# A change to a kernel

A Trainium2 kernel in raw Bass. Each change is traced through the code before it is run; then its result is given, and at the end why.

## The inputs

From the reference program:

~~~python
D_MODEL = 1024
BATCH = 1
SEQ = 2048
DEPTH = 2
CHUNK = 64
HEAD_DIM = 64
RMS_EPS = 1e-6
ATTN_SCALE = HEAD_DIM ** -0.5
A_HEADS = 4
A_V_DIM = 2 * HEAD_DIM
A_QK = A_HEADS * 2 * HEAD_DIM
A_WIDTH = A_HEADS * A_V_DIM
A_Q_BLOCK = 128
B_HEADS = 8
B_KV_HEADS = 2
B_GROUP = B_HEADS // B_KV_HEADS
B_WIDTH = B_HEADS * HEAD_DIM
B_KV = B_KV_HEADS * HEAD_DIM
WINDOW = 128
WINDOW_CHUNKS = WINDOW // CHUNK
T5_BUCKETS = 32
T5_MAX_DIST = 128
C_HEADS = 16
C_WIDTH = C_HEADS * HEAD_DIM
C_LEFT_CHUNKS = 8
C_BAND = (C_LEFT_CHUNKS + 1) * CHUNK
C_REL_CLIP = 128
EVEN_SIZES = (A_QK, A_QK, A_WIDTH, A_WIDTH, B_WIDTH, B_KV, B_KV, B_WIDTH)
EVEN_IN = 2 * A_QK + 2 * A_WIDTH + 2 * B_WIDTH + 2 * B_KV
EVEN_OUT = A_WIDTH + B_WIDTH
ODD_IN = 4 * C_WIDTH
N_EVEN = (DEPTH + 1) // 2
N_ODD = DEPTH // 2
kernel_name = 'chunk_causal_hybrid_diffattn_swa_chunkattn'
_drawn_inputs = setup_inputs
def setup_inputs(seed: int = 0) -> dict:
    key = jax.random.key(seed)
    ks = jax.random.split(key, 12)
    def nrm(k, shape, scale):
        return jax.random.normal(k, shape, jnp.float32) * scale
    return {
        'x': nrm(ks[0], (BATCH, SEQ, D_MODEL), 1.0),
        'norm_g': 1.0 + nrm(ks[1], (DEPTH, D_MODEL), 0.02),
        'final_g': 1.0 + nrm(ks[2], (D_MODEL,), 0.02),
        't5_table': nrm(ks[3], (T5_BUCKETS, A_HEADS + B_HEADS), 0.2),
        'w_in_even': nrm(ks[4], (N_EVEN, D_MODEL, EVEN_IN), D_MODEL ** -0.5),
        'w_out_even': nrm(ks[5], (N_EVEN, EVEN_OUT, D_MODEL), EVEN_OUT ** -0.5),
        'lam_params': nrm(ks[6], (N_EVEN, 4, HEAD_DIM), 0.1),
        'subln_g': 1.0 + nrm(ks[7], (N_EVEN, A_V_DIM), 0.02),
        'sinks': nrm(ks[8], (N_EVEN, B_HEADS), 0.5),
        'w_in_odd': nrm(ks[9], (N_ODD, D_MODEL, ODD_IN), D_MODEL ** -0.5),
        'w_out_odd': nrm(ks[10], (N_ODD, C_WIDTH, D_MODEL), C_WIDTH ** -0.5),
        'c_rel_bias': nrm(ks[11], (N_ODD, C_HEADS, 2 * C_REL_CLIP + 1), 0.2),
    }
def setup_inputs(seed=0):
    import zlib
    import numpy as np
    out = dict(_drawn_inputs(seed))
    spreads = {}
    factors = {'norm_g': 4.019, 'final_g': 7.758, 'subln_g': 8.0, 'sinks': 64.0, 'c_rel_bias': 7.612}
    for name, (base, spread) in spreads.items():
        noise = np.random.default_rng([zlib.crc32(name.encode()), seed]).standard_normal(out[name].shape)
        drawn = base * np.exp(spread * noise) if base else spread * noise
        out[name] = jnp.asarray(drawn.astype(out[name].dtype))
    for name, factor in factors.items():
        out[name] = (out[name] * factor).astype(out[name].dtype)
    return out
~~~

## The kernel

This version passes the check below. Parts that the changes do not touch are left out, as marked.

~~~python
from contextlib import ExitStack
import concourse.bass as bass
from concourse import mybir
F32 = mybir.dt.float32
F32R = mybir.dt.float32r
ALU = mybir.AluOpType
ACT = mybir.ActivationFunctionType
AX = mybir.AxisListType
P = 128
SEQ, D = 2048, 1024
KC = D // P
TILES = SEQ // P
BLK = 512
NBLK = SEQ // BLK
TPB = BLK // P
HD = 64
EPS = 1e-6
SCALE = HD ** -0.5
A_HEADS, B_HEADS, B_GROUP, C_HEADS = 4, 8, 4, 16
# ... lines 20 to 25 left out
REL = 383
# ... lines 27 to 51 left out
class Stage:
    def __init__(self, nc, ctx, name, before=None):
        self.nc, self.ctx, self.name, self.before = nc, ctx, name, before
# ... lines 55 to 58 left out
    def sb(self, name, shape, dt=F32):
        return self.ctx.enter_context(self.nc.sbuf_tensor(f"{self.name}_{name}", shape, dt))
    def ps(self, name, shape):
        return self.ctx.enter_context(self.nc.psum_tensor(f"{self.name}_{name}", shape, F32))
# ... lines 63 to 67 left out
def project(nc, before, name, keep, x_dram, g_dram, w_dram, w_loaded, blocks, slabs, scr, held, ahead, src=None, ready=None):
    with ExitStack() as ctx:
        st = Stage(nc, ctx, name, before)
        norm = g_dram is not None
        HK, HT = KC // 2, BLK
        PASSES = SEQ // (2 * HT)
# ... lines 74 to 88 left out
        XS = 4
# ... lines 90 to 125 left out
        N = len(slabs)
        G = PASSES * N
        PAIRS = TPB
        PREP = TILES // PASSES if norm else 0
        QUADS = ((0, 0), (1, 1), (1, 0), (0, 1))
# ... lines 131 to 136 left out
        LAST, NEXT = N - 1, N
# ... lines 138 to 148 left out
        def arrived(eng, b):
# ... lines 150 to 155 left out
            slot = b[1] % XS if isinstance(b, tuple) else slot_of(b)
# ... lines 157 to 197 left out
        def block_of(n):
            e, quad = divmod(n, 4)
            p, s = divmod(e, N)
            rows, cols = QUADS[quad]
# ... lines 202 to 225 left out
        def _(pool):
# ... lines 227 to 319 left out
            for e in range(2, G):
# ... lines 321 to 324 left out
            for sem in stored_a + stored_b:
                pool.wait_ge(sem, 16 * 2 * (N + ahead.BLOCKS))
            for free, load in ahead.loads():
                pool.wait_ge(mm_done, 7 * (G - 1) + free)
                load(pool)
            ahead.set_bias(pool)
        @block.sync
        def _(sp):
            def load_tile(b):
                if b >= 2 * PAIRS:
# ... lines 335 to 340 stand in the diff
                for q in (PAIRS + 2, PAIRS + 3):
                    half = halves_of(q)[("a11", "a12", "a21", "a22").index(place)]
                    at = HK * P if place in ("a12", "a22") else 0
                    if place == "a22":
                        if norm:
# ... lines 346 to 373 left out
            def spread_row(r):
# ... lines 375 to 377 left out
                rows = bass.AP(tensor=one.tensor, offset=one.offset, ap=[[REL, heads], [0, P], [1, REL]])
                sp.dma_start(scr[("skew_a", "skew_b", "skew_c")[r]][:, :, 0:REL], rows).then_inc(rows_spread, 16)
            def store(n):
                (kind, factor, dest, at), first = block_of(n)
                buf, halves = n % 2, (stored_a[n % 2], stored_b[n % 2])
                if kind == "qk":
                    sp.wait_ge(act_done, n + 1)
                    sp.dma_start(qh[at:at + P, first:first + HT], hi_out[:, buf, :].bitcast(F32)).then_inc(stored_a[buf], 16)
                    sp.wait_ge(dve_done, seconds[n + 1])
                    sp.dma_start(ql[at:at + P, first:first + HT], lo_out[:, buf, :].bitcast(F32)).then_inc(stored_b[buf], 16)
                elif kind == "gate":
                    sp.wait_ge(dve_done, seconds[n + 1])
                    if n >= FINAL:
                        sp.dma_start(gt[at:at + P, first:first + HT], final_place(n)).then_inc(ahead.gates_stored, 16)
                        return
                    for part, sem in enumerate(halves):
                        lo = part * HT // 2
                        sp.dma_start(gt[at:at + P, first + lo:first + lo + HT // 2], hi_out[:, buf, lo:lo + HT // 2].bitcast(F32)).then_inc(sem, 16)
                else:
                    sp.wait_ge(act_done, n + 1)
                    values = hi_out[:, buf, :].bitcast(F32).rearrange("p (t c) -> p t c", c=P)
                    for part, sem in enumerate(halves):
                        if dest == "v0_a":
                            token = first + part * 2 * P
                            sp.dma_start(scr[dest][token:token + 2 * P, at:at + P].rearrange("(t p) c -> p t c", p=P),
                                         values[:, 2 * part:2 * part + 2, :]).then_inc(sem, 16)
                        else:
                            sp.dma_start(scr[dest][at // HD + part][:, first // P:first // P + TPB, :],
                                         values[:, :, part * HD:(part + 1) * HD]).then_inc(sem, 16)
# ... lines 407 to 411 left out
            for e in range(G):
# ... lines 413 to 422 left out
                for n in range(4 * e, 4 * e + 4):
# ... lines 424 to 426 left out
                    if n >= FINAL:
                        ahead.between(sp, n - FINAL, lambda free: sp.wait_ge(mm_done, 7 * (G - 1) + free))
# ... lines 429 to 434 left out
            for sem in stored_a + stored_b:
                sp.wait_ge(sem, 16 * 2 * (G - 1))
# ... lines 437 to 602 left out
        def _(dve):
# ... lines 604 to 745 left out
            if norm:
# ... lines 747 to 751 left out
                low_head(A11)
            else:
# ... lines 754 to 759 stand in the diff
            dve.wait_ge(mm_done, 2)
            dve.wait_ge(copied, 1)
# ... lines 762 to 871 left out
        def _(pe):
# ... lines 873 to 891 left out
            def turn_early(o):
# ... lines 893 to 897 left out
                if o == S2:
                    pe.wait_ge(taken, 6 * LAST)
                if o in (S1, A12, S3, A22):
                    pe.wait_ge(split, turn_at(PAIRS + 1, {S1: A11, A12: S2, S3: S1, A22: A12}[o]) + 1)
                if o == S4:
                    pe.wait_ge(taken, 6 * LAST + 3)
# ... lines 904 to 969 left out
            for e in range(1, G):
# ... lines 971 to 973 left out
                if e == LAST:
                    turn_early(A11)
                for k in range(1, 5):
                    product(e, k)
                    if e == LAST:
# ... lines 979 to 982 left out
                if e == LAST:
# ... lines 984 to 988 left out
                if e == LAST:
                    turn_early(S4)
                if kinds[4 * e + 2] == "v":
# ... lines 992 to 999 stand in the diff
    GATES = 16 * 4
# ... lines 1001 to 1006 stand in the diff
    def load(self, eng, part, row, rows, slots, n, loaded):
        cols = slice(n * BLK, (n + 1) * BLK)
        source = self.scr[part][row:row + 2 * HD, cols].rearrange("(m p) t -> p m t", p=HD)
        eng.dma_start(self.low[rows, slots, cols].bitcast(F32), source).then_inc(loaded, 16)
    def set_bias(self, pool):
        pool.wait_ge(self.bias_loaded, 16)
        self.nc.gpsimd.memset(self.bias[0:HD, NEAR - HD:NEAR], MASKED).then_inc(self.bias_set, 1)
        pool.wait_ge(self.bias_set, 1)
    def keys(self, eng):
        self.keys_of(eng, 0, self.loaded)
# ... lines 1017 to 1028 stand in the diff
        m, s = divmod(slot - 2, 2)
        rows, cols, row = (slice(0, HD), slice(HD, P)), slice(n * BLK, (n + 1) * BLK), m * HD
        for x, part in enumerate(("qh", "ql")):
# ... lines 1032 to 1039 stand in the diff
    BLOCKS = 2 * C_HEADS * HD // SLAB
    GATES = 16 * 4
    FAR, SET = 3 * P, 3
    def __init__(self, nc, ctx, scr, whole):
        self.nc, self.scr, self.whole = nc, scr, whole
        self.place = ctx.enter_context(nc.sbuf_tensor("ahead_place", [P, 3 * D], F32))
        self.bias = self.place[:, 0:4 * (self.FAR + NEAR)].rearrange("p (h j) -> p h j", h=4)
        self.bias_loaded, self.bias_set = (ctx.enter_context(nc.semaphore(f"ahead_{x}")) for x in ("bias_loaded", "bias_set"))
        self.loaded, self.rest_loaded, self.gates_stored = (ctx.enter_context(nc.semaphore(f"band_{x}")) for x in ("ahead", "rest", "gates_stored"))
    def load_bias(self, pool):
        pool.dma_start(self.bias[:, :, self.FAR:self.FAR + NEAR], skewed(self.scr["skew_c"], 0, 4)).then_inc(self.bias_loaded, 16)
    def set_bias(self, pool):
# ... lines 1052 to 1055 left out
        pool.wait_ge(self.bias_loaded, 16)
        nc.gpsimd.memset(bias[0:HD, :, self.FAR + NEAR - HD:self.FAR + NEAR], MASKED).then_inc(self.bias_set, 1)
        pool.wait_ge(self.bias_set, self.SET)
    def one(self, eng, slot, cols, loaded):
        row = C_W * (slot // 2)
        eng.dma_start(self.whole[:, slot, cols].bitcast(F32), self.scr[("qh", "ql")[slot % 2]][row:row + P, cols]).then_inc(loaded, 16)
    def first(self, slot):
        return lambda eng: self.one(eng, slot, slice(0, self.COLS), self.loaded)
    def rest(self, eng):
        for slot in range(4):
            self.one(eng, slot, slice(self.COLS, SEQ), self.rest_loaded)
    def loads(self):
        return [(1, self.load_bias)] + [(slot + 1, self.first(slot)) for slot in range(4)]
    def between(self, sp, n, products):
        if n == 0:
            products(4)
            self.rest(sp)
def skewed(rows, first, heads):
    one = rows[first:first + 1, 0:1, P - 1:P]
    return bass.AP(tensor=one.tensor, offset=one.offset, ap=[[ROW - 1, P], [P * ROW, heads], [1, NEAR]])
# ... lines 1076 to 1081 stand in the diff
        k_sb = [[of[m] for m in range(2)] for of in held]
        q_sb = [[[of[2 + 2 * m + s] for s in range(2)] for m in range(2)] for of in held]
        v_sb = [of[:, :].rearrange("p (t c) -> p t c", c=P) for of in (after.v_flat, own_v)]
        PART = 2 * BLK
        bias_z = st.sb("bias", [P, NEAR + A_HEADS * PART])
        zeros = bias_z[:, 0:PART]
        bias = bias_z[:, NEAR:NEAR + A_HEADS * PART].rearrange("p (h j) -> p h j", h=A_HEADS)
        prob = [[st.sb(f"prob{m}{b}", [P, SEQ]) for b in range(3 - m)] for m in range(2)]
# ... lines 1090 to 1096 stand in the diff
        row_sum = st.sb("row_sum", [P, 2, 2])
        inv_sum = st.sb("inv_sum", [P, 8, 2])
        ratio = st.sb("ratio", [P, 1])
# ... lines 1100 to 1102 left out
        turned = st.ps("turned", [P, 2, BLK])
        o_ps = [st.ps(f"o{i}", [P, P]) for i in range(2)]
        head_loaded = [st.sems(f"head_loaded{b}_", NBLK) for b in range(2)]
        bias_loaded, mask_set, chain = (st.sem(x) for x in ("bias_loaded", "mask_set", "chain"))
        qk_done, moved, exp_done, diff_done, turned_done, prob_t_done, pv_done, out_done, sq_done = (
            st.sem(x) for x in ("qk_done", "moved", "exp_done", "diff_done", "turned_done", "prob_t_done", "pv_done", "out_done", "sq_done"))
        out_turned, out_left = (st.sem(x) for x in ("out_turned", "out_left"))
        stored = st.sems("stored", 2)
# ... lines 1111 to 1116 stand in the diff
            for m in range(2):
                n = i + 1
# ... lines 1119 to 1125 left out
        for g, (h, i) in enumerate(steps):
# ... lines 1127 to 1133 left out
        block = ctx.enter_context(nc.Block())
        def load_map(eng, h, m, n):
            cols = slice(n * BLK, (n + 1) * BLK)
            b, loaded = h % 2, head_loaded[h % 2][n]
            q_at = (2 * h + m) * HD
            k_at = A_W + q_at
            for part_, at, other in ((scr["qh"], 0, HD), (scr["ql"], HD, 0)):
                eng.dma_start(k_sb[b][m][at:at + HD, cols].bitcast(F32), part_[k_at:k_at + HD, cols]).then_inc(loaded, 16)
                eng.dma_start(q_sb[b][m][0][at:at + HD, cols].bitcast(F32), part_[q_at:q_at + HD, cols]).then_inc(loaded, 16)
                eng.dma_start(q_sb[b][m][1][other:other + HD, cols].bitcast(F32), part_[q_at:q_at + HD, cols]).then_inc(loaded, 16)
        @block.sync
        def _(sp):
            def load(h):
                b = h % 2
                for n in range(NBLK):
                    cols = slice(n * BLK, (n + 1) * BLK)
                    if h == 0 and n == 0:
                        continue
# ... lines 1152 to 1157 stand in the diff
            load(1)
# ... lines 1159 to 1165 stand in the diff
                if r == NBLK - 1 and h + 2 == A_HEADS:
                    sp.wait_ge(pv_done, TILES * (h + 1))
# ... lines 1168 to 1174 stand in the diff
            nc.gpsimd.memset(bias[:, 0, PART - TPB * P:PART - NEAR], 0.0).then_inc(mask_set, 1)
            nc.gpsimd.memset(bias_z[:, 0:NEAR], 0.0).then_inc(mask_set, 1)
            nc.gpsimd.memset(bias[:, 0, 0:PART - TPB * P], 0.0).then_inc(mask_set, 1)
            nc.gpsimd.memset(bias[:, 1:A_HEADS, 0:PART - NEAR], 0.0).then_inc(mask_set, 1)
            pool.wait_ge(bias_loaded, 16)
# ... lines 1180 to 1183 left out
            pool.wait_ge(ahead.gates_stored, ahead.GATES)
            after.fill_bias(pool)
        @block.tensor
        def _(pe):
            def qk(g, m, x):
# ... lines 1189 to 1191 left out
                if g == 0 and m == 0 and x == 0:
                    pe.wait_ge(ahead.loaded, ahead.LOADED)
                elif m == 0 and x == 0 and i % TPB == 0:
# ... lines 1195 to 1200 stand in the diff
                for first in range(0, tiles, TPB):
                    some = min(TPB, tiles - first)
# ... lines 1203 to 1208 left out
            def by_halves(source, t, cols):
                for r in range(2):
                    rows = slice(r * HD, (r + 1) * HD)
                    last = nc.tensor.transpose(turned[:, r, t * HD:(t + 1) * HD], source[rows, cols], keep["ident"][rows, rows])
# ... lines 1213 to 1218 left out
            def transposes(g, k):
# ... lines 1220 to 1224 left out
                for t in range(tiles):
                    last = by_halves(prob[0][g % 3], t, slice((at + t) * P, (at + t + 1) * P))
# ... lines 1227 to 1317 left out
        def _(act):
# ... lines 1319 to 1332 left out
            def out_leaves(n):
                act.wait_ge(out_turned, n + 1)
                if n >= 2:
                    act.wait_ge(stored[n % 2], 16 * (n // 2))
# ... lines 1337 to 1344 left out
            act.dma_start(v_sb[0][:, 0:TPB, :], scr["v0_a"][0:BLK, 0:P].rearrange("(t p) c -> p t c", p=P)).then_inc(head_loaded[0][0], 16)
            for g in range(G + 5):
                if 2 <= g < G + 2:
                    leave(g - 2, 0)
                if g < G:
                    exponentials(g, 0)
                if g == 0:
                    act.dma_start(bias[:, 1:A_HEADS, PART - NEAR:PART], skewed(scr["skew_a"], 1, A_HEADS - 1)).then_inc(bias_loaded, 16)
                if 2 <= g < G + 2:
# ... lines 1354 to 1356 left out
                if g < G:
                    exponentials(g, 1)
                if 4 <= g < G + 4:
                    squares(g - 4)
        return st
class SmallReady:
    def __init__(self, nc, ctx, keep, scr, share):
        self.nc, self.keep, self.scr, self.share = nc, keep, scr, share
# ... lines 1365 to 1372 stand in the diff
            for at in (0, HD):
                row = 3 * A_W + b * HD
                sp.dma_start(self.share[4 * b + 2 + x][at:at + HD, :].bitcast(F32), part[row:row + HD, :]).then_inc(loaded, 16)
    def load(self, sp):
        self.load_keys(sp, 0, self.loaded)
        for b in range(2):
            for x, part in enumerate((self.scr["qh"], self.scr["ql"])):
                row = 2 * A_W + b * P
                sp.dma_start(self.share[4 * b + x].bitcast(F32), part[row:row + P, :]).then_inc(self.loaded, 16)
        sp.dma_start(self.v_sb, self.scr["v0_b"].rearrange("h p t d -> p h t d")).then_inc(self.loaded, 16)
    def load_more(self, sp):
        self.load_keys(sp, 1, self.keys_loaded)
    def fill_bias(self, pool):
        nc, bias, masked = self.nc, self.bias, self.masked
        pool.dma_start(bias[:, :, 0:NEAR], skewed(self.scr["skew_b"], 0, B_HEADS)).then_inc(self.bias_loaded, 16)
        pool.wait_ge(self.bias_loaded, 16)
        nc.gpsimd.memset(bias[0:HD, :, NEAR - HD:NEAR], MASKED).then_inc(masked, 1)
        pool.wait_ge(masked, 1)
        nc.gpsimd.memset(bias[0:HD, :, 0:HD], MASKED).then_inc(masked, 1)
        pool.wait_ge(masked, 2)
        nc.gpsimd.memset(bias[HD:P, :, 0:P], MASKED).then_inc(masked, 1)
        pool.wait_ge(masked, 3)
class SecondReady:
    def __init__(self, nc, ctx, w_dram, w_loaded):
# ... lines 1397 to 1402 stand in the diff
            sp.dma_start(self.x[:, b, :], tiles[t]).then_inc(self.x_loaded[b], 16)
    def load_weights(self, pool):
        pool.dma_start(self.w[:, :].rearrange("p (c n) -> p c n", c=KC), self.w_v[:, :, 0:SLAB]).then_inc(self.w_loaded, 16)
class OutputReady:
    def __init__(self, nc, ctx, name, scr, heads, blocks):
        def sb(what, shape):
            return ctx.enter_context(nc.sbuf_tensor(f"{name}_{what}", shape, F32, side="right"))
        self.nc, self.heads, self.earlier = nc, heads, KC - heads // 2
        self.o, self.g = ([blocks[2 * b + x].bitcast(F32).rearrange("p a (c t) -> p (a c) t", t=BLK) for b in range(2)] for x in (0, 1))
        self.wide = sb("wide", [P, 2, KC, P])
        self.sums, self.inv_sums = sb("sums", [P, heads, TILES]), sb("inv_sums", [P, heads, TILES])
        self.mean, self.root = (sb("mean", [P, self.earlier, TILES]), sb("root", [P, self.earlier, TILES])) if self.earlier else (None, None)
        self.inverted, self.widened, self.chained = (ctx.enter_context(nc.semaphore(f"{name}_{x}")) for x in ("inverted", "widened", "chained"))
        self.AHEAD, self.links = 2, [0]
        self.tile_loaded = [ctx.enter_context(nc.semaphore(f"{name}_tile_loaded{i}")) for i in range(TPB)]
        self.stored = [ctx.enter_context(nc.semaphore(f"{name}_stored{i}")) for i in range(TILES // TPB)]
        self.ot, self.gt = (scr[x].rearrange("(c p) t -> p c t", p=P) for x in ("ot", "gt"))
    def load(self, sp):
        for i in range(TPB):
            for buf, part in ((self.o[0], self.ot), (self.g[0], self.gt)):
# ... lines 1423 to 1439 left out
def band_attn(nc, before, name, keep, scr, heads, back, q_row, k_row, v_dram, skew, o_row, w_dram, w_loaded, w_hi, w_lo, post, share, ahead):
    with ExitStack() as ctx:
        st = Stage(nc, ctx, name, before)
        q_sb = [[share[4 * b + x] for x in range(2)] for b in range(2)]
        k_sb = [[share[4 * b + 2 + x] for x in range(2)] for b in range(2)]
        o_out = st.sb("o_out", [P, 2, BLK])
        W_PART = P
        w_raw = st.sb("w_raw", [P, KC, W_PART])
# ... lines 1448 to 1461 left out
        HALF = SEQ // HALVES
# ... lines 1463 to 1466 left out
        bias_loaded = st.sems("bias_loaded", 2)
        bias_set = st.sem("bias_set")
        qk_done, max_done, exp_done, pv_done, o_done = (
            st.sem(x) for x in ("qk_done", "max_done", "exp_done", "pv_done", "o_done"))
        pair_turned, far_begun, main_copied, far_copied = (st.sem(x) for x in ("pair_turned", "far_begun", "main_copied", "far_copied"))
        stored = post.stored
        w_hi_done, w_lo_done = (st.sem(x) for x in ("w_hi_done", "w_lo_done"))
        w_v = w_dram.rearrange("(c p) n -> p c n", p=P)
        HP = heads // 2
        PAIRS = HP * TILES
        GROUP = 4
        STORES = TILES // GROUP
# ... lines 1479 to 1489 left out
        def first_values(eng, n):
            tiles = slice(FIRST[n][0] // P, FIRST[n][1] // P)
            eng.dma_start(v_sb[:, 0, :, tiles, :], values(0, tiles)).then_inc(first_loaded[n], 16)
        def load_qk(eng, hp, n):
            b, cols, loaded = hp % 2, slice(n * HALF, (n + 1) * HALF), pair_loaded[hp % 2][n]
            for x, part in enumerate((scr["qh"], scr["ql"])):
                eng.dma_start(q_sb[b][x][:, cols].bitcast(F32), part[q_row + hp * P:q_row + (hp + 1) * P, cols]).then_inc(loaded, 16)
                eng.dma_start(k_sb[b][x][:, cols].bitcast(F32), part[k_row + hp * P:k_row + (hp + 1) * P, cols]).then_inc(loaded, 16)
        def load_v(eng, hp, n):
            tiles = slice(n * HALF // P, (n + 1) * HALF // P)
            eng.dma_start(v_sb[:, hp % 2, :, tiles, :], values(hp, tiles)).then_inc(v_loaded[hp % 2][n], 16)
        @block.sync
        def _(sp):
# ... lines 1503 to 1507 left out
            def store(hp, r):
                n = STORES * hp + r
                sp.wait_ge(o_done, n + 1)
                rows = slice(o_row + hp * P, o_row + (hp + 1) * P)
                sp.dma_start(scr["ot"][rows, r * BLK:(r + 1) * BLK], o_out[:, n % 2, :]).then_inc(stored[r], 16)
# ... lines 1513 to 1528 left out
        def _(pool):
            def load_bias(hp):
# ... lines 1531 to 1560 left out
        def _(pe):
            def qk(s):
# ... lines 1563 to 1576 left out
                for lo, hi, tile in cuts:
                    for n, (x, y) in enumerate(((0, 0), (0, 1), (1, 0))):
                        for half in range(2):
                            rows = slice(half * HD, (half + 1) * HD)
# ... lines 1581 to 1583 left out
            def transposes(s):
# ... lines 1585 to 1592 left out
                for n in range(len(upper)):
# ... lines 1594 to 1597 left out
                    for part, (a, t) in enumerate((upper[n], lower[n])):
                        rows = slice(part * HD, (part + 1) * HD)
# ... lines 1600 to 1604 left out
            def pv(s):
# ... lines 1606 to 1609 left out
                if s % GROUP == 0 and s >= GROUP:
                    pe.wait_ge(o_done, s // GROUP)
# ... lines 1612 to 1633 left out
        def _(dve):
            def maximum(s, half):
                hp, i = divmod(s, TILES)
                j, n = (2 * s + half) % 4, width(s) * P
                if s == 0 and half == 0:
                    dve.wait_ge(ahead.bias_set, ahead.SET)
# ... lines 1640 to 1665 left out
        def _(act):
# ... lines 1667 to 1673 left out
            def output_leaves(n):
                act.wait_ge(pv_done, (n + 1) * GROUP)
                if n == 0:
                    act.wait_ge(ahead.gates_stored, ahead.GATES)
                if n >= 2:
                    act.wait_ge(stored[(n - 2) % STORES], 16 * ((n - 2) // STORES + 1))
                nc.scalar.activation(o_out[:, n % 2, :], o_ps[:, :], ACT.Copy).then_inc(o_done, 1)
# ... lines 1681 to 1695 left out
def small_attn(nc, before, keep, scr, w_dram, w_loaded, w_hi, w_lo, post, share, ready, ssq, rms):
    with ExitStack() as ctx:
        st = Stage(nc, ctx, "b", before)
        q_sb = [[share[4 * b + x] for x in range(2)] for b in range(2)]
# ... lines 1700 to 1713 stand in the diff
        HALVES = 2
        HALF = SEQ // HALVES
        pair_loaded = [st.sems(f"pair_loaded{b}_", HALVES) for b in range(2)]
        qk_done, max_done, exp_done, turned_done, copied, pv_done, o_done = (
            st.sem(x) for x in ("qk_done", "max_done", "exp_done", "turned_done", "copied", "pv_done", "o_done"))
# ... lines 1719 to 1721 left out
        stored = post.stored
        w_v = w_dram.rearrange("(c p) n -> p c n", p=P)
        HP = B_HEADS // 2
        PER = TILES // TWO
        N = HP * PER
        STORES = TILES // TPB
# ... lines 1728 to 1737 left out
        block = ctx.enter_context(nc.Block())
        def load_q(eng, hp, n):
            b, cols = hp % 2, slice(n * HALF, (n + 1) * HALF)
# ... lines 1741 to 1755 stand in the diff
                            load_q(sp, hp + 1, half)
# ... lines 1757 to 1762 stand in the diff
            st.clear_before(pool)
            def weights(n):
                cols = slice(n * W_PART, (n + 1) * W_PART)
                if n >= 1:
                    pool.wait_ge(w_lo_done, n)
                pool.dma_start(w_raw[:, :, :], w_v[:, :, cols]).then_inc(w_loaded, 16)
                pool.wait_ge(w_loaded, 16 + 16 * n)
# ... lines 1770 to 1775 stand in the diff
            pool.wait_ge(post.inverted, 1)
            post.widen(0, rms)
        @block.tensor
        def _(pe):
            def qk(n):
                hp = n // PER
                b, kb = hp % 2, k_set(hp)
                if n == 0:
                    pe.wait_ge(ready.loaded, ready.LOADED)
                if hp >= 2 and n % PER % (PER // HALVES) == 0:
                    pe.wait_ge(pair_loaded[b][n % PER // (PER // HALVES)], 16 * LOADS * (hp // 2))
                if n == 2 * PER:
                    pe.wait_ge(ready.keys_loaded, ready.KEYS_LOADED)
                if n >= 2:
                    pe.wait_ge(max_done, 2 * TWO * (n - 1))
                for j, i in tiles_of(n):
                    w = width(i)
                    to = slice(j * NEAR + (2 - w) * P, (j + 1) * NEAR)
                    for step, (x, y) in enumerate(((0, 0), (0, 1), (1, 0))):
                        for half in range(2):
                            rows = slice(half * HD, (half + 1) * HD)
                            last = nc.tensor.matmul(logits[n % 2][half][:, to], q_sb[b][x][rows, i * P:(i + 1) * P],
                                                    k_sb[kb][y][rows, (i - w + 1) * P:(i + 1) * P], start=step == 0, stop=step == 2)
                last.then_inc(qk_done, 1)
            def transposes(n):
                if n >= 1:
                    pe.wait_ge(copied, copies[n])
                for j, i in tiles_of(n):
                    for a in range(2):
                        pe.wait_ge(exp_done, 2 * TWO * n + 2 * j + a + 1)
                        for t in range(width(i)):
                            at = (4 * j + 2 * t + a) * HD
                            for part in range(2):
                                rows = slice(part * HD, (part + 1) * HD)
                                last = nc.tensor.transpose(turned[:, part, at:at + HD], prob[rows, n % 2, j, a, t * P:(t + 1) * P], keep["ident"][rows, rows])
                last.then_inc(turned_done, 1)
            def pv(n):
                hp = n // PER
                pe.wait_ge(copied, copies[n + 1])
                if n % 2 == 0 and n >= 4:
                    pe.wait_ge(o_done, n // 2 - 1)
# ... lines 1817 to 1832 left out
        def _(dve):
# ... lines 1834 to 1865 left out
            post.invert(dve, slice(0, post.AHEAD), rms, post.links)
        @block.scalar
        def _(act):
# ... lines 1869 to 1876 left out
            def output_leaves(g):
                act.wait_ge(pv_done, 2 * (g + 1))
                hp, r = divmod(g, STORES)
# ... lines 1880 to 1885 stand in the diff
                if n == N:
                    act.wait_ge(sink_less, 1)
# ... lines 1888 to 1893 left out
def output(nc, before, name, keep, scr, x_dram, w_hi, w_lo, y_dram, norm_dram, gain_dram, post, rms=None, after=None):
    with ExitStack() as ctx:
        st = Stage(nc, ctx, name, before)
        o_sb, g_sb = post.o, post.g
        y_sb = st.sb("y", [P, 2, D])
# ... lines 1899 to 1906 stand in the diff
        spread = st.ps("spread", [P, 2, 2, KC * HD])
        spread_done, scaled = (st.sem(x) for x in ("spread_done", "scaled"))
        gain_loaded = st.sem("gain_loaded")
        blk_loaded, x_loaded, y_stored, n_stored = (st.sems(x, 2) for x in ("blk_loaded", "x_loaded", "y_stored", "n_stored"))
        mixed, hi_done, lo_done, mm_done, y_done = (st.sem(x) for x in ("mixed", "hi_done", "lo_done", "mm_done", "y_done"))
        sq_done, mean_done, root_done, inv_done, normed = (st.sem(x) for x in ("sq_done", "mean_done", "root_done", "inv_done", "normed"))
        ot = scr["ot"].rearrange("(c p) t -> p c t", p=P)
        gt = scr["gt"].rearrange("(c p) t -> p c t", p=P)
        x_v, y_v, n_v = (None if d is None else d.rearrange("(t p) d -> t p d", p=P) for d in (x_dram, y_dram, norm_dram))
        HALVES = ((0, KC // 2), (KC // 2, KC))
        def pieces(t):
            return HALVES if t == 0 else ((0, KC),)
        def after_tile(t):
            return t + 2
        block = ctx.enter_context(nc.Block())
        @block.gpsimd
        def _(pool):
# ... lines 1924 to 1926 left out
            if after is not None:
                after.load_weights(pool)
# ... lines 1929 to 1933 left out
        def _(sp):
            def load_block(b):
# ... lines 1936 to 1938 left out
                sp.wait_ge(post.stored[b], 16 * (post.heads // 2))
                for buf, part in ((o_sb, ot), (g_sb, gt)):
                    sp.dma_start(buf[b % 2][:, :, :], part[:, :, b * BLK:(b + 1) * BLK]).then_inc(blk_loaded[b % 2], 16)
# ... lines 1942 to 1948 left out
            for t in range(TILES):
# ... lines 1950 to 1954 left out
                    load_block(t // TPB + 1)
                if y_v is not None:
# ... lines 1957 to 1967 stand in the diff
            def high(t):
                if t >= 2:
                    act.wait_ge(mm_done, 2 * (t - 1))
                for n, (lo, hi) in enumerate(pieces(t)):
                    act.wait_ge(mixed, n + 1 if t == 0 else after_tile(t))
                    nc.scalar.activation(m_hi[:, t % 2, lo:hi, :], mix[:, lo:hi, :], ACT.Copy).then_inc(hi_done, 1)
            high(0)
            for t in range(TILES):
# ... lines 1976 to 1980 left out
                nc.scalar.activation(n_sb[:, t % 2, :], y_sb[:, t % 2, :], ACT.Square, accum_out=ssq[:, t:t + 1]).then_inc(sq_done, 1)
# ... lines 1982 to 1984 left out
        def _(dve):
# ... lines 1986 to 1990 left out
            def split(t):
# ... lines 1992 to 2004 left out
                def mixture(n):
                    lo, hi = pieces(t)[n]
                    dve.wait_ge(scaled, first + n)
                    nc.vector.tensor_tensor(mix[:, lo:hi, :], o_sb[b % 2][:, lo:hi, tokens], gated[:, lo:hi, :], ALU.mult).then_inc(mixed, 1)
                def low(n):
                    lo, hi = pieces(t)[n]
                    dve.wait_ge(hi_done, first + n)
                    nc.vector.tensor_tensor(m_lo[:, t % 2, lo:hi, :], mix[:, lo:hi, :], m_hi[:, t % 2, lo:hi, :].bitcast(F32), ALU.subtract).then_inc(lo_done, 1)
# ... lines 2013 to 2023 left out
            for t in range(TILES):
# ... lines 2025 to 2027 left out
                if t == 0:
                    for sem in post.stored:
                        dve.wait_ge(sem, 16 * (post.heads // 2))
                if t >= 2:
                    if y_v is not None:
                        dve.wait_ge(y_stored[t % 2], 16 * (t // 2))
                    dve.wait_ge(n_stored[t % 2], 16 * (t // 2))
# ... lines 2035 to 2047 left out
        def _(pe):
            def spreads(t):
# ... lines 2050 to 2052 left out
                for c in range(KC):
                    for r in range(2):
                        rows = slice(r * HD, (r + 1) * HD)
# ... lines 2056 to 2079 left out
A_W = A_HEADS * 2 * HD
# ... lines 2081 to 2085 left out
def trunk(nc, src, out):
    scr = {name: nc.dram_tensor(f"scr_{name}", shape, dt, kind="Internal").ap() for name, shape, dt in (
# ... lines 2088 to 2091 left out
    with ExitStack() as ctx:
# ... lines 2093 to 2096 left out
        def out_weights(where, name):
            return [where.enter_context(nc.sbuf_tensor(f"{name}_{part}", [P, KC, D], F32R, side="right")) for part in ("hi", "lo")]
# ... lines 2099 to 2147 left out
~~~

## The check

Each version is built for the chip and then run in the instruction-level simulator with its race detector on. The run must end, and the outputs must be finite and agree with the reference within bounds. A version can fail by a data race, a semaphore race, a deadlock, NaN or inf, wrong values, a read of memory that it has not written, or a refusal by the build. The simulator fills memory that was never written with NaN and refuses most reads of bytes that still belong to an earlier tile. The race detector takes semaphore waits and drains, with what follows from them, as order. Queue order serves between TensorE's matmuls and transposes, except in the row-tile case below; on another engine it does not order a compute instruction's write after an earlier compute instruction's read, whatever the distance. It also counts as data races, when nothing orders them, two engines on one PSUM bank and 32-partition quadrant, reads included; two matmuls from different row tiles of one tiling mode into one bank and quadrant; and two Pool instructions in which different Q7 cores both read or both write the same 16 partitions, the cores being counted from each operand's start partition. A wait on an engine's compute instruction covers its earlier compute instructions. Most reads of SBUF or PSUM bytes last written under another tensor's name are refused, padding included.

## Change 1, to the kernel above

~~~diff
--- before.py
+++ after.py
@@ -335,6 +335,8 @@
                     sp.wait_ge(x_turned, 7 * PAIRS)
                     if norm:
                         sp.wait_ge(xn_stored, 16 * PREP)
+                    else:
+                        sp.wait_ge(ready.last_stored, 16)
                 sem = lent_loaded if b in LENT else laid_loaded if b in LAID else x_loaded[slot_of(b)]
                 sp.dma_start(tile_at(b), (x_v if b < 2 * PAIRS else xn_v)[tile_of(b)]).then_inc(sem, 16)
             def load_halves(place, o):
@@ -754,6 +756,8 @@
                 for q in range(PAIRS):
                     first_sum_of(q)
                     low(q, A11)
+            if not norm:
+                dve.wait_ge(ready.last_stored, 16)
             low_head(S2)
             low_head(S1)
             x, y, z, w = acc[0:4]
@@ -992,8 +996,9 @@
                     turn_values(4 * e + 2)
         return st
 class FirstAhead:
-    LOADED = 16 * 10
-    MORE_LOADED = 16 * 10
+    LOADED = 16 * 8
+    MORE_LOADED = 16 * 6
+    LAST_LOADED, REST_LOADED = 16 * 2, 16 * 4
     SPARED_BLOCKS = 2
     BLOCKS = 0
     SPARED = 16 * 12
@@ -1001,6 +1006,7 @@
     def __init__(self, nc, ctx, where, scr, low):
         self.scr, self.low = scr, low
         self.nc = nc
+        self.last_loaded, self.rest_loaded = (ctx.enter_context(nc.semaphore(f"first_{x}")) for x in ("last", "rest"))
         self.bias = where.enter_context(nc.sbuf_tensor("first_bias", [P, NEAR], F32))
         self.loaded, self.more_loaded, self.gates_stored, self.bias_loaded, self.bias_set = (
             ctx.enter_context(nc.semaphore(f"first_{x}")) for x in ("ahead", "more", "gates_stored", "bias_loaded", "bias_set"))
@@ -1017,12 +1023,15 @@
     def keys_of(self, eng, n, loaded):
         for part, rows in (("qh", slice(0, HD)), ("ql", slice(HD, P))):
             self.load(eng, part, A_W, rows, slice(0, 2), n, loaded)
+    def more_keys(self, eng):
+        self.keys_of(eng, 1, self.more_loaded)
     def between(self, sp, n, products):
-        products(min(n + 4, 6))
-        if n == 0:
-            self.keys_of(sp, 1, self.more_loaded)
-        for slot in ((2, 3), (4,), (5,), ())[n]:
-            self.query_of(sp, slot, 1, self.more_loaded)
+        if n == 1:
+            products(6)
+            self.query_of(sp, 5, 0, self.last_loaded)
+    def finish(self, sp):
+        for slot in (4, 5):
+            self.query_of(sp, slot, 1, self.rest_loaded)
     def load_bias(self, pool):
         pool.dma_start(self.bias[:, :].unsqueeze(1), skewed(self.scr["skew_a"], 0, 1)).then_inc(self.bias_loaded, 16)
     def query_of(self, eng, slot, n, loaded):
@@ -1032,8 +1041,11 @@
             eng.dma_start(self.low[rows[(x + s) % 2], slot, cols].bitcast(F32), self.scr[part][row:row + HD, cols]).then_inc(loaded, 16)
     def query(self, slot):
         return lambda eng: self.query_of(eng, slot, 0, self.loaded)
+    def more_query(self, slot):
+        return lambda eng: self.query_of(eng, slot, 1, self.more_loaded)
     def loads(self):
-        return [(2, self.load_bias), (2, self.keys)] + [(slot + 1, self.query(slot)) for slot in range(2, 6)]
+        return [(2, self.load_bias), (2, self.keys), (2, self.more_keys), (3, self.query(2)), (3, self.more_query(2)),
+                (4, self.query(3)), (4, self.more_query(3)), (5, self.query(4))]
 class BandAhead:
     COLS = SEQ // 2
     LOADED = 16 * 4
@@ -1076,6 +1088,7 @@
 def diff_attn(nc, before, keep, scr, ssq, share, after, ahead):
     with ExitStack() as ctx:
         st = Stage(nc, ctx, "a", before)
+        out_t = st.sb("out_t", [P, 2, BLK])
         own = st.sb("own", [P, 6, SEQ], F32R)
         own_v = st.sb("own_v", [P, SEQ])
         held = (share, [own[:, x, :] for x in range(6)])
@@ -1090,7 +1103,6 @@
         prob_t = st.sb("prob_t", [P, 2, SEQ])
         SLOTS = 2 * TPB
         out = st.sb("out", [P, SLOTS, P])
-        out_t = st.sb("out_t", [P, 2, BLK])
         square = st.sb("square", [P, P])
         part_max = st.sb("part_max", [P, 2])
         neg_max = st.sb("neg_max", [P, 4])
@@ -1111,6 +1123,7 @@
         LOADS = 13
         steps = [(h, i) for h in range(A_HEADS) for i in range(TILES)]
         G = len(steps)
+        LAST = G // TPB - 1
         parts = {}
         part = 0
         for g, (h, i) in enumerate(steps):
@@ -1152,6 +1165,8 @@
                     if h > 0 or n >= ahead.SPARED_BLOCKS:
                         load_map(sp, h, 0, n)
                         load_map(sp, h, 1, n)
+                    else:
+                        ahead.finish(sp)
                     sp.dma_start(v_sb[b][:, n * TPB:(n + 1) * TPB, :],
                                  scr["v0_a"][cols, h * P:(h + 1) * P].rearrange("(t p) c -> p t c", p=P)).then_inc(head_loaded[b][n], 16)
             load(0)
@@ -1159,7 +1174,7 @@
             for n in range(G // TPB):
                 h, r = divmod(n, NBLK)
                 sp.wait_ge(out_left, n + 1)
-                sp.dma_start(scr["ot"][h * P:(h + 1) * P, r * BLK:(r + 1) * BLK], out_t[:, n % 2, :]).then_inc(stored[n % 2], 16)
+                sp.dma_start(scr["ot"][h * P:(h + 1) * P, r * BLK:(r + 1) * BLK], out_t[:, n % 2, :]).then_inc(after.out_stored if n == LAST else stored[n % 2], 16)
                 if r == NBLK - 1 and h + 2 < A_HEADS:
                     sp.wait_ge(pv_done, TILES * (h + 1))
                     load(h + 2)
@@ -1168,7 +1183,7 @@
                     sp.wait_ge(ahead.gates_stored, ahead.GATES)
                     after.load(sp)
             for b in range(2):
-                sp.wait_ge(stored[b], 16 * (G // TPB // 2))
+                sp.wait_ge(stored[b], 16 * (G // TPB // 2 - b))
         @block.gpsimd
         def _(pool):
             nc.gpsimd.tensor_copy(bias[:, 0, PART - NEAR:PART], ahead.bias[:, :]).then_inc(mask_set, 1)
@@ -1195,6 +1210,9 @@
                     pe.wait_ge(head_loaded[h % 2][i // TPB], 16 * LOADS * (h // 2 + 1) - (ahead.SPARED if h % 2 == 0 and i // TPB < ahead.SPARED_BLOCKS else 0))
                     if h == 0 and i == TPB:
                         pe.wait_ge(ahead.more_loaded, ahead.MORE_LOADED)
+                        pe.wait_ge(ahead.rest_loaded, ahead.REST_LOADED)
+                if g == 0 and m == 1 and x == 0:
+                    pe.wait_ge(ahead.last_loaded, ahead.LAST_LOADED)
                 n, at, tiles = parts[g, m][x]
                 if n >= RING:
                     pe.wait_ge(moved, n - RING + 1)
@@ -1365,8 +1383,8 @@
         self.bias = ctx.enter_context(nc.sbuf_tensor("ready_bias", [P, B_HEADS, NEAR], F32))
         self.v_flat = ctx.enter_context(nc.sbuf_tensor("ready_v", [P, SEQ], F32))
         self.v_sb = self.v_flat[:, :].rearrange("p (h t d) -> p h t d", h=2, d=HD)
-        self.loaded, self.keys_loaded, self.bias_loaded, self.masked = (
-            ctx.enter_context(nc.semaphore(f"ready_{x}")) for x in ("loaded", "keys_loaded", "bias_loaded", "masked"))
+        self.loaded, self.keys_loaded, self.bias_loaded, self.masked, self.out_stored = (
+            ctx.enter_context(nc.semaphore(f"ready_{x}")) for x in ("loaded", "keys_loaded", "bias_loaded", "masked", "out_stored"))
         self.LOADED, self.KEYS_LOADED = 16 * 9, 16 * 4
     def load_keys(self, sp, b, loaded):
         for x, part in enumerate((self.scr["qh"], self.scr["ql"])):
@@ -1397,6 +1415,7 @@
         self.x = ctx.enter_context(nc.sbuf_tensor("ready_x", [P, 2, D], F32, side="right"))
         self.w = ctx.enter_context(nc.sbuf_tensor("ready_w", [P, KC * SLAB], F32, side="right"))
         self.x_loaded = [ctx.enter_context(nc.semaphore(f"ready_x{i}")) for i in range(4)]
+        self.last_stored = ctx.enter_context(nc.semaphore("ready_last_stored"))
         self.w_v, self.w_loaded = w_dram.rearrange("(c p) n -> p c n", p=P), w_loaded
     def load_tiles(self, sp, tiles):
         for b, t in enumerate((TPB, 0)):
@@ -1700,14 +1719,14 @@
         k_sb = [[share[4 * b + 2 + x] for x in range(2)] for b in range(2)]
         v_sb, bias, sums = ready.v_sb, ready.bias, post.sums
         TWO = 2
+        W_PART = P
+        w_raw = st.sb("w_raw", [P, KC, W_PART])
         prob = st.sb("prob", [P, 2, TWO, 2, NEAR])
         prob_t = st.sb("prob_t", [P, 2, 4 * TWO, P])
         o_out = st.sb("o_out", [P, TILES // TPB, BLK])
         neg_max = st.sb("neg_max", [P, B_HEADS, TILES])
         sink_exp = st.sb("sink_exp", [P, B_HEADS, TILES])
         mean, root = post.mean, post.root
-        W_PART = P
-        w_raw = st.sb("w_raw", [P, KC, W_PART])
         logits = [[st.ps(f"logits{b}{half}", [P, BLK]) for half in range(2)] for b in range(2)]
         turned = st.ps("turned", [P, 2, BLK])
         o_ps = st.ps("o", [P, 2, BLK])
@@ -1741,15 +1760,17 @@
             for x, part in enumerate((scr["qh"], scr["ql"])):
                 row = 2 * A_W + hp * P
                 eng.dma_start(q_sb[b][x][:, cols].bitcast(F32), part[row:row + P, cols]).then_inc(pair_loaded[b][n], 16)
+        def store(eng, hp, r):
+            eng.wait_ge(o_done, STORES * hp + r + 1)
+            rows = slice(A_W + hp * P, A_W + (hp + 1) * P)
+            eng.dma_start(scr["ot"][rows, r * BLK:(r + 1) * BLK], o_out[:, r, :]).then_inc(stored[r], 16)
         @block.sync
         def _(sp):
             ready.load_more(sp)
             for hp in range(HP):
                 for r in range(STORES):
-                    n = STORES * hp + r
-                    sp.wait_ge(o_done, n + 1)
-                    rows = slice(A_W + hp * P, A_W + (hp + 1) * P)
-                    sp.dma_start(scr["ot"][rows, r * BLK:(r + 1) * BLK], o_out[:, r, :]).then_inc(stored[r], 16)
+                    if hp < HP - 1 or r == 0:
+                        store(sp, hp, r)
                     if r == 0 and 1 <= hp < HP - 1:
                         sp.wait_ge(qk_done, PER * hp)
                         for half in range(HALVES):
@@ -1757,6 +1778,7 @@
                     if r == 0 and hp == HP - 1:
                         sp.wait_ge(stored[0], 16 * HP)
                         sp.wait_ge(qk_done, PER * hp)
+                        sp.wait_ge(ready.out_stored, 16)
                         post.load(sp)
         @block.gpsimd
         def _(pool):
@@ -1770,6 +1792,7 @@
                 nc.gpsimd.tensor_copy(w_hi[:, :, cols], w_raw[:, :, :]).then_inc(w_hi_done, 1)
                 pool.wait_ge(w_hi_done, 1 + n)
                 nc.gpsimd.tensor_tensor(w_lo[:, :, cols], w_raw[:, :, :], w_hi[:, :, cols].bitcast(F32), ALU.subtract).then_inc(w_lo_done, 1)
+            pool.wait_ge(ready.out_stored, 16)
             for n in range(D // W_PART):
                 weights(n)
             pool.wait_ge(w_lo_done, D // W_PART)
@@ -1880,6 +1903,8 @@
                 if hp >= 1:
                     act.wait_ge(stored[r], 16 * hp)
                 nc.scalar.activation(o_out[:, r, :], o_ps[:, g % 2, :], ACT.Copy).then_inc(o_done, 1)
+                if hp == HP - 1 and r >= 1:
+                    store(act, hp, r)
             for n in range(N + 2):
                 if n < N:
                     exponentials(n)
@@ -1899,8 +1924,9 @@
         x_sb = st.sb("x", [P, 2, D])
         m_hi = st.sb("m_hi", [P, 2, KC, P], F32R)
         m_lo = st.sb("m_lo", [P, 2, KC, P], F32R)
+        gated = st.sb("gated", [P, KC, P])
         n_sb = st.sb("n", [P, 2, D])
-        gated, mix = st.sb("gated", [P, KC, P]), st.sb("mix", [P, KC, P])
+        mix = st.sb("mix", [P, KC, P])
         gain = st.sb("gain", [P, D])
         ssq, mean, root, inv = (st.sb(x, [P, TILES]) for x in ("ssq", "mean", "root", "inv"))
         acc = [st.ps(f"acc{i}", [P, BLK]) for i in range(4)]
@@ -1957,11 +1983,13 @@
                     sp.wait_ge(y_done, 2 * (t + 1))
                     sp.dma_start(y_v[t], y_sb[:, t % 2, :]).then_inc(y_stored[t % 2], 16)
                 sp.wait_ge(normed, t + 1)
-                sp.dma_start(n_v[t], n_sb[:, t % 2, :]).then_inc(n_stored[t % 2], 16)
+                sp.dma_start(n_v[t], n_sb[:, t % 2, :]).then_inc(after.last_stored if after is not None and t == TILES - 1 else n_stored[t % 2], 16)
                 if after is not None and t == TPB + 2:
                     sp.wait_ge(n_stored[0], 16 * (TPB // 2 + 1))
                     after.load_tiles(sp, n_v)
-            for s in n_stored + (y_stored if y_v is not None else []):
+            for i, s in enumerate(n_stored):
+                sp.wait_ge(s, 16 * (TILES // 2 - (1 if after is not None and i == 1 else 0)))
+            for s in y_stored if y_v is not None else []:
                 sp.wait_ge(s, 16 * TILES // 2)
         @block.scalar
         def _(act):
~~~

### Trace

1. Hunks in order.
   - `load_tile`: a wait on `ready.last_stored` for the project without norm.
   - project DVE: the same wait before `low_head(S2)`.
   - `FirstAhead`: counts 8, 6, 2 and 4 times 16, two new semaphores, `more_keys`, `more_query`, `finish`, and new `between` and `loads`.
   - `diff_attn`: `out_t` allocated first, `LAST`, `finish` in `load(0)`, the last store on `after.out_stored`, shortened end waits, and two PE waits.
   - `SmallReady` and `SecondReady`: one semaphore each.
   - `small_attn`: `w_raw` first, a shared `store`, `out_stored` waits on SP and Pool, and ACT storing the last head pair for r of 1 to 3.
   - `output`: `gated` before `n_sb`, the last norm store on `last_stored`, and shortened end waits.

2. Counts in `FirstAhead`. `keys_of` issues 2 DMAs and `query_of` issues 2.
   - `loaded`: keys block 0 (2) and queries 2, 3, 4 (6) make 8, or 128.
   - `more_loaded`: keys block 1 (2) and slots 2, 3 (4) make 6, or 96.
   - `last_loaded`: slot 5, block 0, makes 2, or 32.
   - `rest_loaded`: slots 4 and 5, block 1, make 4, or 64.
   All equal the constants, and each is waited at its full total. Partial DMA completions cannot mislead such a wait.

3. Are the PE reads covered? `q_sb[0][m][s]` is slot 2+2m+s. At g=0, m=0 reads keys and slots 2, 3, covered by `loaded`. At g=0, m=1 reads slots 4, 5. Slot 4 is in `loaded`, and slot 5 is covered by `last_loaded` at x=0. Steps i=0..3 stay within tokens 0..511. At i=4 the PE waits for `more_loaded` and `rest_loaded`, which cover tokens 512..1023. `head_loaded[0][1]` must reach 16*(13-12)=16, which is the v load kept after `finish`. In `load(0)`, n=0 continues, n=1 calls `finish` once, and n=2, 3 use `load_map`. Head 2 has h>0 and never calls it. These counts close.

4. Are the block-1 source rows in DRAM when Pool loads them earlier? Pool first waits for `16 * 2 * (N + ahead.BLOCKS)`, that is 32N, on all four store semaphores. A pass has 4N blocks, 2N per buffer, each adding 16 per semaphore: 32N is exactly the first pass. `PASSES` is 2048/1024=2, so the first pass spans tokens 0..1023. Blocks 0 and 1 are both stored.

5. Are the destination bytes free? A slot of `low` is SEQ*4=8192 bytes, the size of a project operand of 4 chunks by 512 columns. Old block-0 loads used free=2 for slots 0 and 1, and slot+1 afterwards. Block 1 of slots 0..3 now uses 2, 2, 3, 4. If `low` lies operand by operand, both column blocks belong to one operand and become free together. The map from `low` to operands is left out. The printed sizes fit, so this is a dependence, not a fault. Slot 5 keeps product 6 as its gate, now on SP.

6. Can SP stall at `products(6)` after final block 1? The old `between` waited for product 5 there and product 6 one block later. Final gate blocks go to `final_place(n)`. Product 6 would hang only if it needed final store 2 or 3. The printed final path has no buffer reuse that waits for those stores. No cycle is visible.

7. `diff_attn` stores: G=64, G//TPB=16, `LAST`=15. Even n put 8 stores on `stored[0]`; odd n before 15 put 7 on `stored[1]`. The end waits are 128 and 112. ACT at n=15 waits for 16*7=112. None waits for the redirected increment, so there is no deadlock.

8. Store 15 may still read `out_t[:,1,:]` after the stage. `out_t` is 2*512*4=4096 bytes and `w_raw` is 8*128*4=4096 bytes, both first in their stages. If the bases agree, bytes 2048..4095 meet only `w_raw`. Its first write is the Pool DMA after `pool.wait_ge(ready.out_stored, 16)`. The bases depend on context lines left out; `first_bias` in `where` adds 1024 bytes if it lies between. In DRAM the store writes `ot` columns 1536..2047. SP waits for `out_stored` before `post.load`, and `load_block` follows in the next stage.

9. ACT stores in `small_attn`. For g=4*hp+r, with hp=3 and r=1, the copy brings `o_done` to 14 and `store` waits for 4*3+1+1=14. For r=3 it is 16. ACT therefore waits for its own copy before the DMA. The preceding `act.wait_ge(stored[r], 16*hp)` is 48, so the first three SP stores have landed before ACT adds the fourth. SP skips exactly these three stores, so none is doubled. For r=0, SP still supplies the 64 that it then awaits.

10. Those three stores outlive the small stage. Sizes now: `w_raw` 0..4096, `prob` to 12288, `prob_t` to 20480, `o_out` 20480..28672. In output: `y`, `x`, `m_hi`, `m_lo` take 32768, `gated` runs to 36864, and `n_sb` covers 36864..45056. `ready_bias` and `ready_v` take 8192+8192=16384. If these are released before output, `o_out` lies at 36864..45056, exactly on `n_sb`. The old layout also matched at 32768, which explains the move of `gated`. `n_sb` is first written by ACT Square of `y_sb`, and DVE waits for every `post.stored` at 64 when t=0, ahead of `y`. That chain orders the reuse. Is `gated` at 32768..36864 a new risk? Those bytes held half of `prob_t`, which no pending DMA reads.

11. Norm stores in the first output: evens give 8, odds except t=15 give 7. The end waits become 128 and 112, and DVE at t=15 needs 112. The early `load_tiles` wait is 48 after stores 0, 2, 4, 6. Slot reuse before t=6 already required 48, so store 6 cannot replace a missing earlier completion. In the second output `after` is None and all counts stay 128.

12. Store 15 now outlives the output. It writes tokens 1920..2047, tile 15. Pass one has 8 tiles, so tile 15 has b at least 8, where SP waits for `last_stored`. `load_halves` also reaches second-pass tiles; its order after a `load_tile` of b>=8 is in lines left out. On the SBUF side, slot 1 of `n_sb` is 40960..45056 from the output's base. The project map is left out; DVE waits before `low_head(S2)` and SP before late tiles. The first DVE calls, `first_sum_of` and `low(q, A11)`, precede the wait and are safe only if they write elsewhere. No printed line shows an overlap.

13. Added semaphores number four; the total cannot be formed. Tensor sizes do not grow, and every new transfer is HBM to SBUF or back, legal from Pool, SP or ACT.

14. No fault follows from the printed lines. The riskiest new access is the last norm store reading `n_sb` beneath the second project, closed by `dve.wait_ge(ready.last_stored, 16)` and the SP wait if the hidden layout agrees. The exact match of `o_out` with `n_sb` and of `out_t` with `w_raw` supports a pass. The remaining risk is a data race from an unseen placement.

Verdict before the run: it passes the check (chance of passing: 79 in 100).

### Result

The version passed the check.

## Why change 1 passed

A near version failed with a data race:

~~~text
RaceCondition: Single-core race (core 0)
WRITE(o0_gated) without proper synchronization with prior op READ(b_o_out) that updates post0_stored2 to 64, but this WRITE only waited on post0_stored2 >= 48. The prior op is SDMA packets on HWDGE queue of Activation (qActDynamicHW) engines 0,1,2,3,4,5,6,7,8,9,10,11,12,13,14,15 (#3 on engine 0).
Prior Instruction I-14109 : ACT DMACopy wait:S[b_o_done]>=15 out=[dt.float32@scr_ot_set+1836032:[[2048, 128], [1, 512]]] in=[dt.float32@b_o_out_set+1024:[[2048, 128], [1, 512]]] queue=qActDynamicHW mode=Copy oob_is_err=True cce_op=AluOpType.bypass single_packet=False ant_dge_precooked=True  update:S[post0_stored2]+=16
[cut]
~~~

From that version to this one:

~~~diff
--- before.py
+++ after.py
@@ -1925,6 +1925,7 @@
         m_hi = st.sb("m_hi", [P, 2, KC, P], F32R)
         m_lo = st.sb("m_lo", [P, 2, KC, P], F32R)
+        gated = st.sb("gated", [P, KC, P])
         n_sb = st.sb("n", [P, 2, D])
-        gated, mix = st.sb("gated", [P, KC, P]), st.sb("mix", [P, KC, P])
+        mix = st.sb("mix", [P, KC, P])
         gain = st.sb("gain", [P, D])
         ssq, mean, root, inv = (st.sb(x, [P, TILES]) for x in ("ssq", "mean", "root", "inv"))
~~~

The weak point is `b_o_out`. Its last stores now leave from ACT (`store(act, hp, r)` for r of 1 to 3) and can still be reading SBUF while the output stage begins. The stage-b tensors before it take 4096 + 8192 + 8192 bytes, so `o_out` starts at 20480. Adding the 16384 bytes of `ready_bias` and `ready_v` puts it at 36864 to 45056 in the output stage's space. That base is inferred from the printed shapes.

With `gated = st.sb("gated", [P, KC, P])` before `n_sb`, `gated` takes 32768 to 36864, old `prob_t` bytes that no pending DMA reads. `n_sb` takes 36864 to 45056, all of `o_out`. `n_sb` is written from `y_sb`, and DVE at t == 0 first waits `dve.wait_ge(sem, 16 * (post.heads // 2))`, 64, on every `post.stored`.

The near version declared `gated` after `n_sb`, at 40960. The message names that pair: a read at `b_o_out_set+1024` elements, 4096 bytes in, the r = 2 slice that starts at 40960, with `o0_gated` written after only `post0_stored2 >= 48`. 48 is three stores and the fourth makes 64. The rule, from the check and the message, is that a compute write needs a wait covering the pending read of a DMA on an SP or ACT queue; the DMA page likewise makes the full completion count the proof.

On a chip. No chip run of this version is shown, and a pass in the simulator leaves that open.

The trace in hindsight. The forecast was right. Step 10 decided it: it placed `o_out` at 36864..45056, "exactly on `n_sb`", put `gated` at 32768..36864 on old `prob_t` bytes, and closed the reuse with the DVE waits for 64. The near run agrees with that base, since slice r = 2 then starts at 40960, where `gated` would have begun; the message itself prints no SBUF addresses. Step 14 ranked another access, the last norm store, as riskiest. Steps 5, 8 and 12 rested on left-out placement of `low`, `out_t` against `w_raw`, and the project map; the pass settles them for the simulator only. The closing doubt, a race "from an unseen placement", is settled the same way.

To carry over. When stores are moved so that they outlive their stage, place the source buffer's bytes under the next stage's tensors, and check that the first writer of each overlapping tensor follows a wait for the full store count, here 64 and not 48.
